# A change to a kernel

A Trainium2 kernel in Tile. Each change is traced through the code before it is run; then its result is given, and at the end why.

## The inputs

From the reference program:

~~~python
D_MODEL = 1024
BATCH = 1
SEQ = 4096
DEPTH = 1
DEC_BATCH = 8
DEC_SEQ = 8
PAST_LEN = 16384
PAGE_SIZE = 128
HEAD_DIM = 64
D_RWKV = D_MODEL // 2
D_ATTN = D_MODEL - D_RWKV
N_RWKV_HEADS = D_RWKV // HEAD_DIM
N_Q_HEADS = D_ATTN // HEAD_DIM
N_KV_HEADS = 2
Q_PER_KV = N_Q_HEADS // N_KV_HEADS
WINDOW = 128
D_DECAY_LORA = 64
D_AAA_LORA = 64
D_PLE = 256
D_SHIFT = 3 * D_RWKV + D_DECAY_LORA + D_AAA_LORA
D_KV = N_KV_HEADS * HEAD_DIM
D_IN = D_SHIFT + D_RWKV + D_ATTN + 2 * D_KV + D_ATTN
NORM_EPS = 1e-6
LNX_EPS = 64e-5
NEG_INF = -1e30
kernel_name = 'hymba_rwkv7_swa_sink_step'
_first_inputs = setup_inputs
_narrow_inputs = setup_inputs
~~~

The reference program's inputs, by name, type and shape:

~~~text
x_prompt: float32 [1, 4096, 1024]
x_sample: float32 [8, 8, 1024]
state_rwkv: float32 [1, 8, 8, 64, 64]
state_shift: float32 [1, 8, 1, 1664]
cache_k: float32 [1, 8, 128, 2, 64]
cache_v: float32 [1, 8, 128, 2, 64]
p_prompt: float32 [1, 1, 4096, 256]
p_sample: float32 [1, 8, 8, 256]
g_norm: float32 [1, 1024]
w_in: float32 [1, 1024, 3456]
mu_shift: float32 [1, 1664]
w0: float32 [1, 512]
w_dec2: float32 [1, 64, 512]
a0: float32 [1, 512]
w_a2: float32 [1, 64, 512]
k_k: float32 [1, 512]
k_a: float32 [1, 512]
r_k: float32 [1, 8, 64]
lnx_w: float32 [1, 512]
lnx_b: float32 [1, 512]
q_norm_w: float32 [1, 64]
k_norm_w: float32 [1, 64]
sinks: float32 [1, 8]
w_out: float32 [1, 1024, 1024]
g_ple: float32 [1, 1024]
w_ple_gate: float32 [1, 1024, 1024]
w_ple_proj: float32 [1, 256, 1024]
~~~

## The kernel

This version passes the check below. Parts that the changes do not touch are left out, as marked.

~~~python
import heapq
from contextlib import ExitStack
import numpy as np
import concourse.bass as bass
import concourse.tile as tile
from concourse import mybir
from concourse.masks import make_identity
from concourse._compat import with_exitstack
F32 = mybir.dt.float32
F32R = mybir.dt.float32r
F16 = mybir.dt.float16
BF16 = mybir.dt.bfloat16
I32 = mybir.dt.int32
U32 = mybir.dt.uint32
# ... lines 15 to 24 left out
GN = 2
AB = 5
SUP = 256
# ... lines 28 to 30 left out
EXP_M_HALF = 0.6065306597126334
RSQRT_MAGIC = 1597463007.0
V_MU = 0
V_W0 = 13
V_A0 = 17
V_KK = 21
V_KA = 25
V_RK = 29
V_GN = 33
V_GP = 41
# ... lines 41 to 54 stand in the diff
def shape_constants():
    r = np.arange(128)[:, None] % 64
    c = np.arange(64)[None, :]
    f = lambda m: np.broadcast_to(m, (128, m.shape[1])).astype(np.float32)
    cm = np.zeros((128, M_ALL), np.float32)
    def put(col, m):
        cm[:, col:col + m.shape[1]] = f(m)
# ... lines 62 to 70 stand in the diff
    for i, b in enumerate((1, 2, 4, 8, 16, 32)):
        put(M_LEV + 64 * i, f((r // (2 * b) == c // (2 * b)) & (r // b != c // b) & (c < r)) - eye)
    t = np.arange(SUP)[None, :]
    put(M_RST, f(t % CH != 0))
    put(M_RSTS, f(c % 8 != 0))
    put(M_IND, (np.arange(128)[:, None] // 64 == np.arange(2)[None, :]))
    put(M_BROW, f(r // 8 == np.arange(8)[None, :]))
    q = np.arange(128)[:, None]
    k = np.arange(128)[None, :]
    am = np.concatenate([k > q, k >= q, k > q % 8, np.arange(8)[None, :] <= q % 8], 1).astype(np.float32)
    return cm, am
class Pools:
    def __init__(self, by_tag, other):
        self.by_tag, self.other = by_tag, other
    def tile(self, shape, dt, tag, **kw):
        return self.by_tag.get(tag, self.other).tile(shape, dt, tag=tag, **kw)
# ... lines 87 to 107 left out
def hybrid_step(ctx: ExitStack, tc: tile.TileContext, I, O):
    nc = tc.nc
    T = I["x"].shape[0]
    NSUP = T // SUP
    NT = T // 128
    vec, act, pool, pe, sync = nc.vector, nc.scalar, nc.gpsimd, nc.tensor, nc.sync
    cst = ctx.enter_context(tc.tile_pool(name="cst", bufs=1))
    drp = ctx.enter_context(tc.tile_pool(name="drp", bufs=1, space=DRAM))
    def bc(ap, n):
        return ap.rearrange("p (a o) -> p a o", o=1).to_broadcast([ap.shape[0], ap.shape[1], n])
    def bcm(ap, n):
        return ap.rearrange("p (o a) -> p o a", o=1).to_broadcast([ap.shape[0], n, ap.shape[1]])
# ... lines 120 to 122 left out
    with tc.high_priority(offset=3000):
        sync.dma_start(vecs, I["vecs"])
    def vcol(c):
        return vecs[:, c:c + 1]
    wsl = ctx.enter_context(tc.tile_pool(name="wsl", bufs=1))
# ... lines 128 to 131 left out
    y_d = [drp.tile([SUP, 512], F32, name=f"y_d{j}") for j in range(NSUP)]
    y_d.append(drp.tile([NS, 512], F32, name="y_ds"))
    q_d = [drp.tile([128, NQ], F32, name=f"q_d{i}") for i in range(NT)]
    q_d.append(drp.tile([NS, NQ], F32, name="q_ds"))
    z_d = [drp.tile([128, DM], F32, name=f"z_d{i}") for i in range(NT)]
    z_d.append(drp.tile([NS, DM], F32, name="z_ds"))
    def together(calls, after=()):
        for i, (out, lhs, rhs) in enumerate(calls):
            ins = pe.matmul(out, lhs, rhs, start=True, stop=True)
            follow(ins, i, after)
    def alternate(a, b):
        return [x for pair in zip(a, b) for x in pair]
    def follow(ins, i, after=()):
# ... lines 145 to 150 left out
    def rsqrt_steps(tmp, x, y, scale, floor_, eps, who=""):
        p, n = x.shape[0], x.shape[1]
        xx = tmp.tile([128, 10], F32, tag="rs_x" + who, name="rs_x", bufs=2)[:p, :n]
        xh = tmp.tile([128, 10], F32, tag="rs_h" + who, name="rs_h", bufs=2)[:p, :n]
        t = tmp.tile([128, 10], F32, tag="rs_t" + who, name="rs_t", bufs=2)[:p, :n]
        a = tmp.tile([128, 10], F32, tag="rs_a" + who, name="rs_a", bufs=2)[:p, :n]
# ... lines 157 to 161 left out
        pool.tensor_scalar(xh, xx, -0.5, 0.0, ALU.mult, ALU.add)
        for it in range(3):
            pool.tensor_tensor(t, a, a, ALU.mult)
            pool.tensor_tensor(t, t, xh, ALU.mult)
            pool.tensor_scalar(t, t, 1.0, 1.5, ALU.mult, ALU.add)
            pool.tensor_tensor(y if it == 2 else a, t, a, ALU.mult)
    def rsqrt_column(tmp, x, y, scale, eps):
        p = x.shape[0]
# ... lines 170 to 176 left out
    def col_max(tmp, ps, mx, out):
        m = tmp.tile([128, 1], F32, tag="cm_m", name="cm_m", bufs=1)
        vec.tensor_reduce(m, mx, AX.X, ALU.max, apply_absolute_value=True)
        vec.tensor_scalar(m, m, 1e-30, None, ALU.max)
        ex = tmp.tile([128, 256], F32, tag="nex", name="cm_x", bufs=1)[:, 0:128]
# ... lines 182 to 184 left out
    def weight_scale(tmp, psum, mx, g, ng, col, post):
        if g is not None:
            m3 = mx.rearrange("p (g k) -> p g k", k=KT)
            vec.tensor_tensor(m3, m3, bcm(g, ng), ALU.mult)
        top = tmp.tile([128, 1], F32, tag="sw_t", name="sw_t", bufs=1)
# ... lines 190 to 192 left out
        gs = tmp.tile([128, KT], F32, tag="sw_g", name="sw_g", bufs=2)
# ... lines 194 to 200 left out
    def split(st, gs, hi, lo):
        act.activation(hi, st, AF.Copy, scale=gs)
        vec.scalar_tensor_tensor(lo, st, gs, hi, ALU.mult, ALU.subtract)
    def resident_weights(tmp, psum, W, src, groups, gcol, temp, cols, post):
        parts, S = {}, []
        for i, (a, b) in enumerate(groups):
# ... lines 207 to 210 left out
            def peak(k, d):
                if k == 0:
                    d["mx"] = tmp.tile([128, KT], F32, tag="sw_r", name="sw_r", bufs=4)
# ... lines 214 to 216 left out
            def convert(k, d, i=i, a=a, b=b):
                st, gs = d[k], d["gs"][:, k:k + 1]
                v = W[k][:, a:b].bitcast(F16)
# ... lines 220 to 226 left out
    def streamed_weights(tmp, psum, src, c0, groups, gcol, col, post, after=None):
# ... lines 228 to 237 left out
        def peak(k, g):
            if not d:
                d["mx"] = tmp.tile([128, 2 * KT], F32, tag="sw_m", name="sw_m", bufs=1)
# ... lines 241 to 249 left out
        def convert(k, g):
            a, b = groups[g]
            st = fetch(k, g)
            w = wsl.tile([128, 512], F32, tag="parts", name="parts", bufs=2).bitcast(F16)[:, 0:2 * (b - a)].rearrange(
# ... lines 254 to 256 left out
            if k % 2 == 0:
                wd[k // 2, g] = drp.tile([128, 2, 2, b - a], F16, name=f"wd{col}_{k}{g}")
# ... lines 259 to 263 left out
    def read_weights(wd, kk, g):
        n = wd[kk, g].shape[-1]
        w = ring().rearrange("p k n -> p (k n)").bitcast(F16)[:, 0:4 * n].rearrange("p (k i n) -> p k i n", k=2, i=2)
# ... lines 267 to 270 left out
    def embed_scales(tmp, psum):
        srcs = [(0, I["pT"], k, a, min(a + 512, T)) for k in range(2) for a in range(0, T, 512)]
        srcs += [(0, I["psT"], k, 0, NS) for k in range(2)]
        srcs += [(1, I["w_proj"], k, a, a + 512) for k in range(2) for a in (0, 512)]
        d, L = {}, []
        first = [min(i for i, x in enumerate(srcs) if x[0] == w) for w in range(2)] + [len(srcs)]
        def peak(i, w, src, k, a, b):
            if not d:
                d["mx"] = tmp.tile([128, 2 * KT + 8], F32, tag="sw_p", name="sw_p", bufs=1)
# ... lines 280 to 282 left out
        def scale():
            top = tmp.tile([128, 2], F32, tag="sw_q", name="sw_q", bufs=1)
# ... lines 285 to 290 left out
        for i, x in enumerate(srcs):
# ... lines 292 to 294 left out
    def phase1():
        with ExitStack() as es:
            sp = [es.enter_context(tc.tile_pool(name=f"p1{n}", bufs=2)) for n in "bcde"]
            ck = es.enter_context(tc.tile_pool(name="p1k", bufs=1))
            pg = es.enter_context(tc.tile_pool(name="p1g", bufs=1, space=PSUM))
            pw = es.enter_context(tc.tile_pool(name="p1w", bufs=1, space=PSUM))
            pm = es.enter_context(tc.tile_pool(name="p1m", bufs=2, space=PSUM))
            pi = es.enter_context(tc.tile_pool(name="p1i", bufs=2, space=PSUM))
            pc = es.enter_context(tc.tile_pool(name="p1h", bufs=1, space=PSUM))
            py = es.enter_context(tc.tile_pool(name="p1y", bufs=1, space=PSUM))
            cm = ck.tile([128, M_END], F32, name="cm")
            sync.dma_start(cm, I["masks"][:, 0:M_END])
# ... lines 307 to 326 stand in the diff
            vec.tensor_scalar(dv[:, 17:21], vecs[:, V_A0:V_A0 + 4], 0.5, None, ALU.mult)
            vec.tensor_scalar(dv[:, 21:25], vecs[:, V_KA:V_KA + 4], 0.5, None, ALU.mult)
# ... lines 329 to 341 stand in the diff
            sync.dma_start(lnb, I["lnx_b"])
            shin = ck.tile([128, NFB, 8], F32, name="shin")
            sync.dma_start(shin, I["shift"])
            carry = ck.tile([128, NFB], F32, name="carry")
            pool.memset(carry, 0.0)
# ... lines 347 to 353 stand in the diff
            for a in range(M_END, M_ALL, 512):
                b = min(a + 512, M_ALL)
                t = sb.tile([128, 512], F32, tag="z", name="mt")
                sync.dma_start(t[:, 0:b - a], I["masks"][:, a:b])
                vec.tensor_copy(cm16[:, a - M_END:b - M_END], t[:, 0:b - a])
            LAST = {}
            D1 = (0, 10, 12, 14)
            def temp1(i, k):
                if i > 1 and k < KT - 1:
                    return None
                if i == 0:
                    tag, bufs = ("AR", AB) if k < AB else ("UV", 3)
                else:
                    tag, bufs = ("TM", "LA")[k // 4] if i == 1 else "Ar", 4
                return sb.tile([128, 512], F32, tag=tag, name="wt", bufs=bufs)
            steps1, W1 = resident_weights(sb, mps, WS, I["w_in"], G1, V_GN, temp1, D1, 1.0 / XS)
            steps2, wdq = streamed_weights(sb, mps, I["w_in"], DSH, G2, V_GN, 2, 1.0 / XS)
            steps3, wdz = streamed_weights(sb, mps, I["w_in"], DSH + NQ, G3, V_GN, 4, 1.0 / XS)
            steps4, wdo = streamed_weights(sb, mps, I["w_out"], 0, G3, None, 6, 0.5, LAST)
            steps5, wdg = streamed_weights(sb, mps, I["w_gate"], 0, G3, V_GP, 8, 1.0 / XS, LAST)
# ... lines 374 to 380 left out
            def group_tile(u, key, shape, bufs):
                g = GD.setdefault(u // GN, {})
                if key not in g:
                    g[key] = sb.tile(shape, F32, tag=key, name=key, bufs=bufs)
# ... lines 385 to 391 left out
            NEXT = dict(zip(ORDER, ORDER[1:]))
            units = [(j, p) for j in range(NSUP + 1) for p in range(4)]
            UD = {}
            SD = {}
            def info(j):
                smp = j == NSUP
                return smp, (NS if smp else SUP), (1 if smp else 4)
            def x_tok(j, h):
                smp, n, nch = info(j)
                n = NS if smp else 128
                if j == ORDER[0]:
                    xt = sb.tile([128, 256], F32, tag="krv"[h % 3], name="xtok", bufs=3)[:n]
                else:
                    xt = sb.tile([128, 256], F32, tag="xtok", name="xtok", bufs=XT)[:n]
                r0 = 0 if smp else j * SUP + 128 * (h // 4)
                sync.dma_start(xt, I["xs" if smp else "x"][r0:r0 + n, 256 * (h % 4):256 * (h % 4) + 256])
                SD.setdefault(j, {})["x", h] = xt
            def x_feat(j, k):
                smp, n, nch = info(j)
                xf = sb.tile([128, 2, SUP], F32, tag="xf", name="xf", bufs=2)[:, :, :n]
                src = I["xsT"] if smp else I["xT"][:, j * SUP:(j + 1) * SUP]
                sync.dma_start(xf, src[128 * k:128 * k + 256].rearrange("(k p) t -> p k t", p=128))
                SD.setdefault(j, {})["xf", k] = xf
            def x_stats(j):
                L = []
                smp, n, nch = info(j)
                d = SD.setdefault(j, {})
                np_ = NS if smp else 128
                nh = 1 if smp else 2
                ss2 = sb.tile([128, 2, 4], F32, tag="ss2", name="ss2")[:np_, :nh]
                ss = sb.tile([128, 2], F32, tag="ss", name="ss")[:np_, :nh]
                def sq(h):
                    act.activation(d["x", h], d["x", h], AF.Square, accum_out=ss2[:, h // 4, h % 4:h % 4 + 1])
# ... lines 425 to 428 left out
                rs = sb.tile([128, 2], F32, tag="rs", name="rs")[:np_, :nh]
                def rstd():
                    vec.tensor_reduce(ss, ss2, AX.X, ALU.add)
                    rsqrt_steps(sb, ss, rs, 1.0 / DM, None, 1e-6)
                L.append((3.0, rstd))
                def spread():
                    ps = pg.tile([128, SUP], F32, tag="g", name="rb_ps")
                    for h in range(nh):
                        ex = sb.tile([128, 128], F32, tag="rex", name="rex", bufs=1)
                        vec.tensor_copy(ex[:np_], rs[:, h:h + 1].to_broadcast([np_, 128]))
                        pe.transpose(ps[:, h * 128:h * 128 + np_], ex[:np_], ident[:np_, :np_])
                    rb = sb.tile([128, SUP], F32, tag="rb", name="rb", bufs=1)[:, :n]
                    act.activation(rb, ps[:, :n], AF.Copy, scale=XS)
                    d["rb"] = rb
                L.append((1.0, spread))
                return L
            def x_split(j, k):
                smp, n, nch = info(j)
                d = SD[j]
                xf, rb = d["xf", k], d["rb"]
                t, bufs = ("s", 4) if smp else ("", XB)
                xh = sb.tile([128, 2, n], F16, tag="xh" + t, name="xh", bufs=bufs)
                xl = sb.tile([128, 2, n], F16, tag="xl" + t, name="xl", bufs=bufs)
                vec.tensor_tensor(xf, xf, bcm(rb, 2), ALU.mult)
                act.activation(xh, xf, AF.Copy)
                vec.tensor_tensor(xl, xf, xh, ALU.subtract)
                for i in range(2):
                    d["xh", k + i], d["xl", k + i] = xh[:, i], xl[:, i]
                if k + 4 < KT:
                    x_feat(j, k + 4)
            def gemm(j, blk, fin):
                smp, n, nch = info(j)
                st = {}
                def part(k):
                    if k == 0:
                        st["ps"] = pg.tile([128, SUP], F32, tag="g", name="g_ps")[:, :n]
                    xh, xl = SD[j]["xh", k], SD[j]["xl", k]
                    pos = 0 if blk == 12 else 3 * (blk % 4) + (2, 1, 3)[blk // 4]
                    grp = max(pos - 1, 0) // 3
                    wh, wl = W1[k, grp]
                    c = 128 * pos - G1[grp][0]
                    cs = slice(c, c + 128)
                    ps = st["ps"]
                    pe.matmul(ps, wh[:, cs], xh, start=k == 0, stop=False)
                    pe.matmul(ps, wh[:, cs], xl, start=False, stop=False)
                    LAST["g"] = pe.matmul(ps, wl[:, cs], xh, start=False, stop=k == KT - 1)
# ... lines 475 to 480 left out
            def shift(j, blk, ps, out):
                smp, n, nch = info(j)
# ... lines 483 to 485 left out
                act.activation(out, ps, AF.Copy, scale=om)
                if smp:
                    pv = ps.rearrange("p (b t) -> p b t", t=8)
                    ov = out.rearrange("p (b t) -> p b t", t=8)
                    vec.scalar_tensor_tensor(ov[:, :, 1:8], pv[:, :, 0:7], mud, ov[:, :, 1:8], ALU.mult, ALU.add)
                    vec.scalar_tensor_tensor(ov[:, :, 0], shin[:, blk, :], mu, ov[:, :, 0], ALU.mult, ALU.add)
                    act.activation(shin[:, blk, :], pv[:, :, 7], AF.Copy, scale=d1)
                else:
                    vec.scalar_tensor_tensor(out[:, 1:n], ps[:, 0:n - 1], mud, out[:, 1:n], ALU.mult, ALU.add)
                    vec.scalar_tensor_tensor(out[:, 0:1], carry[:, blk:blk + 1], mu, out[:, 0:1], ALU.mult, ALU.add)
                    act.activation(carry[:, blk:blk + 1], ps[:, n - 1:n], AF.Copy, scale=d1)
# ... lines 497 to 510 stand in the diff
                        shift(j, blk, ps, t)
# ... lines 512 to 525 stand in the diff
                    act.activation(ta, ps2, AF.Tanh, scale=0.5, bias=dcol(17 + p))
                    d["L"], d["ta"] = th, ta
                    pool.tensor_scalar(th, th, -0.5 * EXP_M_HALF, -0.5 * EXP_M_HALF, ALU.mult, ALU.add)
                L = gemm(j, 12, lora)
                for p in range(4):
                    L += gemm(j, 4 + p, fin(p, "k", 4 + p))
                    L.append((0.0, lambda p=p: dec(p)))
                    L += gemm(j, p, fin(p, "r", p))
                    last = gemm(j, 8 + p, fin(p, "v", 8 + p))
                    L += last
                return L
            def stage_w(j):
                halves = [(j, 0), (j, 1)] + ([(NSUP, 0)] if j == ORDER[0] else [])
                L = []
                def part(k, i, g, st):
                    jj, h = halves[i]
                    d, m = SD[jj], NS if jj == NSUP else 128
                    if k == 0:
                        st["ps"] = pw.tile([128, 512], F32, tag="w", name="w_ps")[:m, :st["n"]]
                    if i == 0 and k % 2 == 0:
                        st["w", k // 2] = read_weights(wdq if g < 2 else wdz, k // 2, g % 2)
                    xh, xl = d["xh", k][:, 128 * h:128 * h + m], d["xl", k][:, 128 * h:128 * h + m]
# ... lines 548 to 550 left out
                    for x, i in ((xh, 0), (xl, 0), (xh, 1)):
                        for a in range(0, st["n"], c):
                            pe.matmul(st["ps"][:, a:a + c], x, w[:, k % 2, i, a:a + c], start=k == 0 and x is xh and i == 0 and a == 0, stop=k == KT - 1 and i == 1 and a + c == st["n"])
                def fin(i, g, st):
# ... lines 555 to 557 left out
                    if g < 2:
                        act.activation(z, st["ps"], AF.Copy, scale=dsc[:m, 2:3])
                    else:
                        act.activation(z, st["ps"], AF.Tanh, scale=dsc[:m, 5:6])
                        vec.scalar_tensor_tensor(z, z, 1.0, st["ps"], ALU.add, ALU.mult)
                    act.dma_start((q_d if g < 2 else z_d)[i][:, a:b], z)
                for g, (a, b) in enumerate(G2 + G3):
                    st = {"n": b - a}
                    for i, (jj, h) in enumerate(halves):
# ... lines 567 to 576 left out
            def stage_c(u):
                j, p = units[u]
                smp, n, nch = info(j)
                d = UD[u]
                nb = 8 if smp else 4
                sg = n // nb
                hw = NS if smp else 128
                nh = 1 if smp else 2
# ... lines 585 to 587 left out
                def s1():
                    sq = sb.tile([128, SUP], F32, tag="fc", name="sq", bufs=2)[:, :n]
# ... lines 590 to 592 left out
                    vec.tensor_tensor_scan(lw, rsts if smp else rst, lw, 0.0, ALU.mult, ALU.add)
# ... lines 594 to 603 left out
                def s3():
# ... lines 605 to 613 left out
                    f = sb.tile([128, SUP], F32, tag="fc", name="fac", bufs=2)[:, :n]
# ... lines 615 to 618 left out
                def s3a():
                    d["k2"] = sb.tile([128, SUP], F32, tag="k2", name="k2", bufs=1)[:, :n]
                L.append((0.0, s3a))
                L.append((1.0, s3))
                def s4():
                    AR = sb.tile([128, 4, 2, CH], F32, tag="AR", name="AR", bufs=AB)
                    BK = sb.tile([128, 4, 2, CH], F32, tag="BK", name="BK", bufs=3)
                    d["AR"], d["BK"] = AR, BK
                    if smp:
# ... lines 628 to 634 left out
                    for q in range(2):
                        qs = slice(64 * q, 64 * q + 64)
                        d["w_ab"].append(pool.tensor_tensor(bk[1 - q][qs], c_seg(d["k2"])[qs], c_seg(d["L"])[qs], ALU.mult))
                    vec.scalar_tensor_tensor(d["r"], d["r"], vcol(V_RK + p), d["k2"], ALU.mult, ALU.mult)
                L.append((1.0, s4))
                def s5():
                    ex = sb.tile([128, 256], F32, tag="nex", name="nex", bufs=1).rearrange(
# ... lines 642 to 644 left out
                    ps = pm.tile([128, SUP], F32, tag="m", name="nb_ps")
# ... lines 646 to 650 left out
                def s6():
                    vec.tensor_tensor(d["ta"], d["ta"], d["k"], ALU.mult)
                    d["w_ab"].append(vec.tensor_tensor(d["art"], c_seg(d["k"]), d["P"][:, :, 0:sg], ALU.mult))
                    for q in range(2):
                        qs = slice(64 * q, 64 * q + 64)
                        d["w_ab"].append(vec.tensor_tensor(d["bk"][q][qs], c_seg(d["ta"])[qs], c_seg(d["L"])[qs], ALU.mult))
                L.append((1.0, s6))
                def s8():
# ... lines 659 to 661 left out
                    bo = group_tile(u, "bo", [128, GN, nch], 3)
                    for q in range(2):
                        os_ = slice(64 - 64 * q, 128 - 64 * q)
                        for h in range(min(nch, 2)):
                            act.activation(bo[os_, h::2], pb[64 * h:64 * h + 64, :nh, q], AF.Copy)
                    d["bo"] = bo
                L.append((1.0, s8))
                def s9():
# ... lines 670 to 674 left out
                    if smp:
                        d["s0"] = (UV.rearrange("p c q f -> p (c q f)")[:, 128:512].rearrange("p (b v) -> p b v", v=64),
                                   d["AR"][:, 1])
                        src = I["srwkv"][p].rearrange("p (b v) -> p b v", v=64)
                        sync.dma_start(d["s0"][0], src[:, 0:6])
                        sync.dma_start(d["s0"][1], src[:, 6:8])
                    for q in range(2):
                        os_ = slice(64 - 64 * q, 128 - 64 * q)
                        for r in range(min(nch, 2)):
                            act.activation(UV[os_, r:nch:2, q, :],
                                                      ps[64 * r:64 * r + 64, :nh, 64 * q:64 * q + 64], AF.Copy)
                L.append((1.0, s9))
                return L
            HALF = [slice(0, 64), slice(64, 128)]
            def stage_d(g):
                us = [g * GN + i for i in range(GN)]
                j = units[us[0]][0]
                smp, n, nch = info(j)
                ds = [UD[u] for u in us]
                d = GD[g]
                nb = GN * nch
                L = []
                def a0():
                    for e in ds:
                        e["LA"] = sb.tile([128, 2, 4, 64], F32, tag="LA", name="LA", bufs=4)
                        e["Ar"] = sb.tile([128, 2, 4, 64], F32, tag="Ar", name="Ar", bufs=4)
                    d["Nf"] = nf[1 if smp else 0]
                L.append((0.0, a0))
                def with_states(e):
                    ps = pi.tile([128, 8, 2, 8], F32, tag="i", name="x_ps")
                    AR = e["AR"]
                    for b in range(8):
                        sv = e["s0"][0][:, b] if b < 6 else e["s0"][1][:, b - 6]
                        for qs in HALF:
                            pe.matmul(ps[qs, b], sv[qs], AR[qs, 0, :, 8 * b:8 * b + 8], start=True, stop=True)
                    act.activation(AR[:, 2].rearrange("p i (b t) -> p b i t", t=8), ps, AF.Copy)
                if smp:
                    for e in ds:
                        L.append((0.5, lambda e=e: with_states(e)))
                def tmat(i):
                    e = ds[i]
                    pss = [pi.tile([128, 4, 128], F32, tag="i", name="t_ps") for q in range(2)]
# ... lines 717 to 729 stand in the diff
                            act.activation(e["LA"][qs, q], e["AR"][qs, :, 0, :], AF.Copy)
                for i in range(GN):
                    L.append((1.76, lambda i=i: tmat(i)))
                def m0():
                    Nf = d["Nf"][:, :nb]
                    M = d["M"] = mbd[:, :, :nb]
                    for q, hs in enumerate(HALF):
                        own = slice(64 * q, 64 * q + 64)
                        act.activation(M[hs, 0, :, own], Nf[hs], AF.Copy)
                        vec.tensor_tensor(M[hs, 1, :, own], Nf[hs], M[hs, 0, :, own], ALU.subtract)
                    DG = sb.tile([128, 2, GN * 4, 64], F16, tag="DG", name="DG", bufs=2)[:, :, :nb]
                    vec.tensor_tensor(DG[:, 1], Nf, bcm(mg1, nb), ALU.mult)
                    d["DG"] = DG
                L.append((1.2, m0))
                def tmt(e):
                    ps = pm.tile([128, 4, 128], F32, tag="m", name="bk_ps")
                    for c in range(nch):
                        pe.transpose(ps[:, c, :], e["BK"][:, c].rearrange("p a t -> p (a t)"), ident)
                    e["TM"] = sb.tile([128, 4, 2, 64], F32, tag="TM", name="TM", bufs=4)
                    act.activation(e["TM"][:, :nch].rearrange("p c q f -> p c (q f)"), ps[:, :nch], AF.Copy)
                for e in ds:
                    L.append((0.45, lambda e=e: tmt(e)))
                def mm(ps, lhs, rhs, fixed=False):
                    return [(ps[hs, m, :], lhs[hs, m, :], rhs[hs] if fixed else rhs[hs, m, :])
                            for m in range(nb) for hs in HALF]
                def mmd(ps, part, rhs):
                    together([(ps[:, m, :], d["M"][:, part, m], rhs(m)) for m in range(nb)])
                def mm2(ps, lhs1, lhs2, rhs, after):
                    i = 0
                    for m in range(nb):
                        for lhs, first in ((lhs1, True), (lhs2, False)):
                            for hs in HALF:
                                follow(pe.matmul(ps[hs, m, :], lhs[hs, m, :], rhs[hs, m, :], start=first, stop=not first),
# ... lines 763 to 766 left out
                def f16t(tag, bufs):
                    return sb.tile([128, GN * 4, 64], F16, tag=tag, name=tag, bufs=bufs)[:, :nb]
                def lev1():
                    ps = psn()
                    mmd(ps, 0, lambda m: eye16)
                    vec.tensor_tensor(d["DG"][:, 0], ps, bcm(msk[1], nb), ALU.mult)
                L.append((0.6, lev1))
                def levz(b):
# ... lines 775 to 777 left out
                    vec.tensor_tensor(Z, ps, bcm(msk[b], nb), ALU.mult)
                    d["Z"] = Z
                def levd(b):
                    DG, Z = d["DG"], d["Z"]
                    DN = sb.tile([128, 2, GN * 4, 64], F16, tag="DG", name="DG", bufs=2)[:, :, :nb]
                    p0, p1 = psn("dg_ps"), psn("dg_ps")
                    together(alternate(mm(p1, Z, DG[:, 1]), mm(p0, DG[:, 1], Z)))
                    act.activation(DN[:, 0], p0, AF.Copy)
                    act.activation(DN[:, 1], p1, AF.Copy)
                    d["DG"] = DN
                levels = (2, 4) if smp else (2, 4, 8, 16, 32)
# ... lines 789 to 792 left out
                def lastd():
# ... lines 794 to 796 left out
                    act.activation(d["D6"], ps, AF.Copy)
                L.append((0.6, lastd))
                def nz():
# ... lines 800 to 805 left out
                    vec.tensor_tensor(Zf, ps, bcm(mfin, nb), ALU.mult)
                    d["Zf"] = Zf
                L.append((1.2, nz))
                def lastg():
                    ps = psn()
                    together(mm(ps, d["D6"], eye16, fixed=True))
                    d["G6"], d["Zh"], d["Zl"] = f16t("G6", 1), f16t("Z", 3), f16t("Zl", 1)
                    d["w_z"] = [act.activation(d["G6"], ps, AF.Copy)]
                    act.activation(d["Zh"], d["Zf"], AF.Copy)
                    d["w_z"].append(vec.tensor_tensor(d["Zl"], d["Zf"], d["Zh"], ALU.subtract))
                L.append((0.6, lastg))
                def ng():
# ... lines 818 to 820 left out
                    act.activation(G, ps, AF.Copy)
# ... lines 822 to 824 left out
            def stage_e(g):
                us = [g * GN + i for i in range(GN)]
                j = units[us[0]][0]
                smp, n, nch = info(j)
# ... lines 829 to 832 left out
                nb = GN * nch
                L = []
                UV, G, P = d["UV"], d["G"], d["Pe"]
                def y0():
                    d["yc"] = sb.tile([128, GN * 4, 64], F32, tag="yc", name="yc", bufs=1)[:, :nb]
                    d["y"] = d["yc"].rearrange("p (i c) f -> p i c f", c=nch)
                    d["ybank"] = py.tile([128, 2, 2, GN, 64], F32, tag="y", name="y_ps")
                    for q, hs in enumerate(HALF):
                        if smp:
                            pool.memset(UV[hs, :, 0, q], 0.0)
                        else:
                            d["w_uv"] = [act.activation(UV[hs, :, 0, q], S[sg][hs], AF.Copy)]
# ... lines 845 to 847 left out
                def u0(c):
                    ps = chunk_ps("u0_ps")
                    together([(ps[hs, i], e["LA"][:, q, c], UV[:, i, c, q])
                              for i, e in enumerate(ds) for q, hs in enumerate(HALF)], d["w_uv"])
                    us_ = sb.tile([128, GN, 64], F32, tag="us", name="us", bufs=1)
                    act.activation(us_, ps, AF.Copy)
                    d["us"] = us_
                def u1(c):
                    ps = chunk_ps("u1_ps")
                    d["yps"] = d["ybank"][:, c % 2]
                    together(alternate([(ps[hs, i], G[hs, i * nch + c, :], d["us"][hs, i])
                                        for i in range(GN) for hs in HALF],
                                       [(d["yps"][HALF[1 - q], 0, i], e["AR"][hs, c, 1, :], UV[hs, i, c, q])
                                        for i, e in enumerate(ds) for q, hs in enumerate(HALF)]))
                    for q, hs in enumerate(HALF):
                        d["w_uv"] = [act.activation(UV[hs, :, c, q], ps[hs], AF.Copy)]
                def st_(c):
                    ps = chunk_ps("s_ps")
                    together(alternate([(ps[hs, i], e["TM"][:, c, q], UV[:, i, c, q])
                                        for i, e in enumerate(ds) for q, hs in enumerate(HALF)],
                                       [(d["yps"][HALF[1 - q], 1, i], e["Ar"][:, q, c], UV[:, i, c, q])
                                        for i, e in enumerate(ds) for q in range(2)]), d["w_uv"])
                    t = sb.tile([128, GN, 64], F32, tag="sp", name="sp", bufs=1)
                    vec.tensor_tensor(t, ps, S[sg], ALU.add)
                    if c + 1 < nch:
                        for q, hs in enumerate(HALF):
                            d["w_uv"] = [vec.tensor_tensor(UV[hs, :, c + 1, q], t[hs], bc(P[hs, :, c], 64), ALU.mult)]
# ... lines 875 to 877 left out
                def yy(c):
                    act.activation(d["y"][:, :, c], d["yps"][:, 0], AF.Copy)
                    vec.tensor_tensor(d["y"][:, :, c], d["y"][:, :, c], d["yps"][:, 1], ALU.add)
                def sample(i):
                    e, p = ds[i], pairs[i]
                    LA, Ar, AR, BK, TM = (e[x] for x in ("LA", "Ar", "AR", "BK", "TM"))
# ... lines 884 to 886 left out
                    for q in range(2):
                        pe.matmul(ps[HALF[q]], LA[:, q, 0], uv[:, 0, q], start=True, stop=False)
                    for q in range(2):
                        qs, X = HALF[q], AR[HALF[q], 2]
                        pe.matmul(ps[qs], X[:, 0], ident[qs, qs], start=False, stop=True)
# ... lines 892 to 933 left out
                def n2():
# ... lines 935 to 938 left out
                    rs = sb.tile([128, GN * 4], F32, tag="yrs", name="yrs")[:, :nb]
# ... lines 940 to 942 left out
                def n3():
# ... lines 944 to 946 left out
                    for q in range(2):
                        os_ = HALF[1 - q]
# ... lines 949 to 954 left out
                    for i, p in enumerate(pairs):
                        cs, ms = slice(64 * p, 64 * p + 64), slice(i * nch, i * nch + nch)
# ... lines 957 to 1014 left out
            for j in ORDER:
                smp = j == NSUP
# ... lines 1017 to 1051 left out
    def phase_b():
        with ExitStack() as es:
            sp = [es.enter_context(tc.tile_pool(name=f"p2{n}", bufs=2)) for n in "naoh"]
# ... lines 1055 to 1057 left out
            class One:
                def tile(self, shape, dt, name):
                    return sp[0].tile(shape, dt, name=name, bufs=1)
            ck = One()
# ... lines 1062 to 1134 left out
            def stage_n(i):
# ... lines 1136 to 1138 left out
                def ssq():
                    sq = sb.tile([128, 640], F32, tag="sq", name="sq", bufs=1)[:n]
                    act.activation(sq, d["qkv"][:, 0:640], AF.Square)
                    ss = sb.tile([128, 16], F32, tag="ss", name="ss")[:n, :10]
# ... lines 1143 to 1199 left out
                def f():
                    d["qT"] = sb.tile([128, 8, 128], F16, tag="qT", name="qT")
                    sync.dma_start_transpose(out=d["qT"], in_=d["q16"].rearrange("p h a d -> p (h a d)"))
                    d["kT"] = sb.tile([128, 2, 2, 128], F16, tag="kT", name="kT", bufs=3)
                    sync.dma_start_transpose(out=d["kT"].rearrange("p g h t -> p (g h) t"),
                                             in_=d["k16"].rearrange("p g h a d -> p (g h a d)"))
# ... lines 1206 to 1221 left out
                        pp = pq.tile([128, 4, 128], F32, tag="sp", name="sp_ps")
# ... lines 1223 to 1288 left out
            def stage_s():
# ... lines 1290 to 1293 left out
                def kv():
# ... lines 1295 to 1307 left out
                    qs = sb.tile([128, 8, 4, 8], F32, tag="Pc", name="qs")
# ... lines 1309 to 1340 left out
                def pv():
# ... lines 1342 to 1359 left out
                    os_ = wsl.tile([128, 512], F32, tag="prep", name="osm", bufs=2)[:, 0:256].rearrange("p (b t) -> p b t", t=64)
# ... lines 1361 to 1383 left out
            def gemm(get, nk, n, L, fin):
                st = {}
                def part(k):
                    if k == 0:
                        st["ps"] = pg.tile([128, 512], F32, tag="g", name="g_ps")[:n]
                    h, l, wh, wl = get(k)
                    pe.matmul(st["ps"], h, wh, start=k == 0, stop=False)
                    pe.matmul(st["ps"], h, wl, start=False, stop=False)
                def low(k):
                    h, l, wh, wl = get(k)
# ... lines 1394 to 1401 left out
            def stage_o(i):
# ... lines 1403 to 1425 left out
                def fin(c):
                    def f(ps):
                        cs = slice(512 * c, 512 * c + 512)
                        if c == 0:
                            d["h"] = sb.tile([128, DM], F32, tag="h", name="h")[:n]
                        vec.scalar_tensor_tensor(d["h"][:, cs], ps, d["od"], d["x"][:, cs], ALU.mult, ALU.add)
                        if c == 1:
                            ss = sb.tile([128, 2], F32, tag="hs", name="hs")[:n, :1]
                            sq = sb.tile([128, DM], BF16, tag="sh", name="hsq")[:n]
                            act.activation(sq, d["h"], AF.Square, accum_out=ss)
                            rs = sb.tile([128, 2], F32, tag="hr", name="hr")[:n, :1]
                            rsqrt_column(sb, ss, rs, 1.0 / DM / XS / XS, 1e-6 / XS / XS)
                            d["th"], d["tl"] = split(d["h"], rs, n)
                            psplit()
# ... lines 1440 to 1443 left out
            def stage_h(i):
# ... lines 1445 to 1448 left out
                    def f(ps):
                        d["g", c] = sb.tile([128, 512], F32, tag="gt", name="gt")[:n]
                        act.activation(d["g", c], ps, AF.Tanh, scale=dsc[:n, 9:10])
                    return f
                def ple(c):
                    def f(ps):
                        cs = slice(512 * c, 512 * c + 512)
                        t = d["g", c]
                        vec.scalar_tensor_tensor(t, t, 1.0, ps, ALU.add, ALU.mult)
                        vec.scalar_tensor_tensor(t, t, dsc[:n, 18:19], d["h"][:, cs], ALU.mult, ALU.add)
                        dst = O["ys"] if i == NT else O["y"][i * 128:(i + 1) * 128]
                        sync.dma_start(dst[:, cs], t)
# ... lines 1461 to 1483 left out
def build(nc, shapes_in, shapes_out):
    I = {k: nc.dram_tensor(f"in_{k}_dram", s, F32, kind="ExternalInput").ap() for k, s in shapes_in.items()}
# ... lines 1486 to 1551 left out
~~~

## The check

Each version is built for the chip and then run in the instruction-level simulator with its race detector on. The run must end, and the outputs must be finite and agree with the reference within bounds. A version can fail by a data race, a semaphore race, a deadlock, NaN or inf, wrong values, a read of memory that it has not written, or a refusal by the build. The simulator fills memory that was never written with NaN and refuses most reads of bytes that still belong to an earlier tile. Tile gives a tile its slot at its first write; tiles of one tag take their slots in the order in which the code first writes them, while other ready work may be reordered; a deadlock over slots is found when the kernel is built.

## Change 1, to the kernel above

~~~diff
--- before.py
+++ after.py
@@ -41,14 +41,16 @@
 V_QN = 49
 NVEC = 50
 M_LR = 0
-M_LRS = 128
-M_EYE = 256
-M_FIN = 320
-M_G1 = 384
-M_IND = 448
+M_LRS = 64
+M_IND = 128
 M_BROW = M_IND + 2
 M_END = M_BROW + 8
-M_LEV = M_END
+M_LRU = M_END
+M_LRSU = M_LRU + 64
+M_EYE = M_LRSU + 64
+M_FIN = M_EYE + 64
+M_G1 = M_FIN + 64
+M_LEV = M_G1 + 64
 M_RST = M_LEV + 6 * 64
 M_RSTS = M_RST + SUP
 M_ALL = M_RSTS + NS
@@ -62,9 +64,9 @@
     eye = f(r == c)
     seg = f(r // 8 == c // 8)
     put(M_LR, f(r < c))
-    put(M_LR + 64, f(r <= c))
+    put(M_LRU, f(r <= c))
     put(M_LRS, f(r < c) * seg)
-    put(M_LRS + 64, f(r <= c) * seg)
+    put(M_LRSU, f(r <= c) * seg)
     put(M_EYE, eye)
     put(M_FIN, f(c < r) - eye)
     put(M_G1, f((r // 2 == c // 2) & (r < c)) - eye)
@@ -307,20 +309,18 @@
             cm16 = ck.tile([128, M_ALL - M_END], F16, name="cm16")
             def mk(c, w=64):
                 return cm[:, c:c + w]
-            mlr, mlrs = mk(M_LR, 128), mk(M_LRS, 128)
-            eye, mfin, mg1 = mk(M_EYE), mk(M_FIN), mk(M_G1)
             mk16 = lambda c, w: cm16[:, c - M_END:c - M_END + w]
+            mlr, mlrs = (mk(M_LR), mk16(M_LRU, 64)), (mk(M_LRS), mk16(M_LRSU, 64))
+            eye16, mfin, mg1 = mk16(M_EYE, 64), mk16(M_FIN, 64), mk16(M_G1, 64)
             msk = {b: mk16(M_LEV + 64 * i, 64) for i, b in enumerate((1, 2, 4, 8, 16, 32))}
             rst, rsts = mk16(M_RST, SUP), mk16(M_RSTS, NS)
             ind2, brow = mk(M_IND, 2), mk(M_BROW, 8)
             nf = [ck.tile([128, GN * (4 if i == 0 else 1), 64], F32, name=f"nf{i}") for i in range(2)]
             for t in nf:
                 pool.memset(t, 0.0)
-                vec.tensor_tensor(t, t, bcm(eye, t.shape[1]), ALU.subtract)
+                vec.tensor_tensor(t, t, bcm(eye16, t.shape[1]), ALU.subtract)
             mbd = ck.tile([128, 2, GN * 4, 128], F16, name="mbd")
             pool.memset(mbd, 0.0)
-            eye16 = ck.tile([128, 64], F16, name="eye16")
-            vec.tensor_copy(eye16, eye)
             dv = ck.tile([128, 42], F32, name="dv")
             vec.tensor_scalar(dv[:, 0:13], vecs[:, V_MU:V_MU + 13], -1.0, 1.0, ALU.mult, ALU.add)
             vec.tensor_scalar(dv[:, 13:17], vecs[:, V_W0:V_W0 + 4], 0.5, None, ALU.mult)
@@ -329,13 +329,14 @@
             vec.tensor_scalar(dv[:, 25:29], vecs[:, V_KA:V_KA + 4], -0.5, 1.0, ALU.mult, ALU.add)
             def dcol(c):
                 return dv[:, c:c + 1]
-            wlh = ck.tile([128, 512], F32R, name="wlh")
-            wll = ck.tile([128, 512], F32R, name="wll")
-            wl = sp[0].tile([128, 512], F32, tag="z", name="wl")
-            sync.dma_start(wl[0:64], I["w_dec2"])
-            sync.dma_start(wl[64:128], I["w_a2"])
-            act.activation(wlh, wl, AF.Copy)
-            vec.tensor_tensor(wll, wl, wlh.bitcast(F32), ALU.subtract)
+            wlr = []
+            for x in ("w_dec2", "w_a2"):
+                w2 = ck.tile([128, 512], F32R, name=x)
+                wl = sp[0].tile([128, 512], F32, tag="z", name="wl")
+                sync.dma_start(wl[0:64], I[x])
+                act.activation(w2[0:64], wl[0:64], AF.Copy)
+                vec.tensor_tensor(w2[64:128], wl[0:64], w2[0:64].bitcast(F32), ALU.subtract)
+                wlr.append(w2)
             lnw = ck.tile([128, 256], F32, name="lnw")
             sync.dma_start(lnw, I["lnx_w"])
             lnb = ck.tile([128, 256], F32, name="lnb")
@@ -347,7 +348,7 @@
             G1 = [(0, 512), (512, 896), (896, 1280), (1280, DSH)]
             G2 = [(0, 384), (384, NQ)]
             mps = lambda: pm.tile([128, 128], F32, tag="m", name="cm_ps")
-            tags = [("z sw_m sw_t sw_g sw_r sw_p sw_q cm_m rex xtok xf ss2 ss rs rb xh xl xhs xls rs_x rs_h rs_t rs_a lor t1 t2", sp[0]),
+            tags = [("z sw_m sw_t sw_g sw_r sw_p sw_q cm_m rex xtok xf ss2 ss rs rb xh xl xhs xls rs_x rs_h rs_t rs_a t10 t11 t20 t21", sp[0]),
                     ("k r v L ta fc nk rs_xc rs_hc rs_tc rs_ac k2 P nex", sp[1]),
                     ("BK DG Z D6 Zf G6 Zl", sp[2])]
             sb = Pools({t: p for names, p in tags for t in names.split()}, sp[3])
@@ -497,14 +498,19 @@
             def stage_b(j):
                 smp, n, nch = info(j)
                 def lora(ps):
-                    lr = sb.tile([128, SUP], F32, tag="lor", name="lor", bufs=1)[:, :n]
+                    lr = sb.tile([128, SUP], F32, tag="nex", name="lor", bufs=1)[:, :n]
                     shift(j, 12, ps, lr)
                     act.activation(lr[0:64], lr[0:64], AF.Tanh)
-                    t1 = sb.tile([128, SUP], F32R, tag="t1", name="t1", bufs=1)[:, :n]
-                    t2 = sb.tile([128, SUP], F32R, tag="t2", name="t2", bufs=1)[:, :n]
-                    act.activation(t1, lr, AF.Copy)
-                    vec.tensor_tensor(t2, lr, t1.bitcast(F32), ALU.subtract)
-                    SD[j]["lor"] = t1, t2
+                    SD[j]["lor"] = []
+                    for i, hs in enumerate((slice(0, 64), slice(64, 128))):
+                        t1 = sb.tile([128, SUP], F32R, tag=f"t1{i}", name="t1", bufs=1)[:, :n]
+                        t2 = sb.tile([128, SUP], F32R, tag=f"t2{i}", name="t2", bufs=1)[:, :n]
+                        os_ = slice(64 - 64 * i, 128 - 64 * i)
+                        act.activation(t1[hs], lr[hs], AF.Copy)
+                        act.activation(t1[os_], lr[hs], AF.Copy)
+                        vec.tensor_tensor(t2[hs], lr[hs], t1[hs].bitcast(F32), ALU.subtract)
+                        vec.tensor_tensor(t2[os_], lr[hs], t1[hs].bitcast(F32), ALU.subtract)
+                        SD[j]["lor"].append((t1, t2))
                 def fin(p, key, blk):
                     def f(ps):
                         t = sb.tile([128, SUP], F32, tag=key, name=key, bufs=3)[:, :n]
@@ -512,14 +518,13 @@
                         UD.setdefault(4 * j + p, {})[key] = t
                     return f
                 def dec(p):
-                    t1, t2 = SD[j]["lor"]
                     d = UD[4 * j + p]
                     ps = pm.tile([128, SUP], F32, tag="m", name="d_ps")[:, :n]
                     ps2 = pm.tile([128, SUP], F32, tag="m", name="a_ps")[:, :n]
                     cs = slice(p * 128, p * 128 + 128)
-                    for i, (w, t) in enumerate(((wlh, t1), (wlh, t2), (wll, t1))):
-                        for o, hs in ((ps, slice(0, 64)), (ps2, slice(64, 128))):
-                            pe.matmul(o, w[hs, cs], t[hs], start=i == 0, stop=i == 2)
+                    for o, w, ts in zip((ps, ps2), wlr, SD[j]["lor"]):
+                        for i, t in enumerate(ts):
+                            pe.matmul(o, w[:, cs], t, start=i == 0, stop=i == 1)
                     th = sb.tile([128, SUP], F32, tag="L", name="L")[:, :n]
                     act.activation(th, ps, AF.Tanh, scale=0.5, bias=dcol(13 + p))
                     ta = sb.tile([128, SUP], F32, tag="ta", name="ta")[:, :n]
@@ -717,13 +722,13 @@
                     together([(pss[q][:, c, :], e["BK"][qs, c].rearrange("p a t -> p (a t)"),
                                e["AR"][qs, c].rearrange("p a t -> p (a t)"))
                               for c in range(nch) for q, qs in reversed(list(enumerate(HALF)))], e["w_ab"])
-                    mk_ = mlrs if smp else mlr
+                    mk0, mk1 = mlrs if smp else mlr
                     for q, qs in enumerate(HALF):
                         os_, ps = HALF[1 - q], pss[q]
-                        vec.copy_predicated(d["Nf"][qs, i * nch:(i + 1) * nch], bcm(mk_[qs, 0:64].bitcast(U32), nch),
+                        vec.copy_predicated(d["Nf"][qs, i * nch:(i + 1) * nch], bcm(mk0[qs].bitcast(U32), nch),
                                             ps[qs, :nch, 0:64])
-                        vec.tensor_tensor(e["LA"][os_, q, :nch], ps[os_, :nch, 0:64], bcm(mk_[os_, 0:64], nch), ALU.mult)
-                        vec.tensor_tensor(e["Ar"][:, q, :nch], ps[:, :nch, 64:128], bcm(mk_[:, 64:128], nch), ALU.mult)
+                        vec.tensor_tensor(e["LA"][os_, q, :nch], ps[os_, :nch, 0:64], bcm(mk0[os_], nch), ALU.mult)
+                        vec.tensor_tensor(e["Ar"][:, q, :nch], ps[:, :nch, 64:128], bcm(mk1, nch), ALU.mult)
                         if smp:
                             pool.memset(e["LA"][qs, q, :nch], 0.0)
                         else:
~~~

### Trace

1. The diff in order.
 - Mask offsets: `M_LRS` 128→64, `M_IND` 448→128. `M_EYE`, `M_FIN` and `M_G1` move above `M_END`, and `M_LRU` and `M_LRSU` are new.
 - `shape_constants`: the inclusive masks go to `M_LRU` and `M_LRSU`.
 - Phase 1 masks: `eye`, `mfin`, `mg1` and the inclusive masks become fp16 views of `cm16`. The separate `eye16` tile and its copy go. The `nf` setup reads `eye16`.
 - `wlh`/`wll` become two stacked tiles, `wlr`, through tag "z".
 - Tags: `lor t1 t2` become `t10 t11 t20 t21`.
 - `lora`: `lr` takes tag "nex", and four F32R tiles replace two.
 - `dec`: four matmuls with K=128 replace six with K=64.
 - `tmat`: `mk_` becomes `mk0, mk1`.

2. Offsets. `M_LR`=0..64, `M_LRS`=64..128, `M_IND`=128, `M_BROW`=130, `M_END`=138. Then `M_LRU`=138, `M_LRSU`=202, `M_EYE`=266, `M_FIN`=330, `M_G1`=394, `M_LEV`=458, `M_RST`=842, `M_RSTS`=1098. `NS` is DEC_BATCH·DEC_SEQ = 64, so `M_ALL`=1162. The old `M_END` was 458, so `M_LEV` and everything after it keeps its column. No two `put` calls overlap. This closes.

3. The conversion loop `range(M_END, M_ALL, 512)`: trip one is a=138, b=650; trip two is a=650, b=1162. Both are 512 wide and fit `t` of [128, 512]. The fp16 destinations are `cm16[:, 0:512]` and `[:, 512:1024]`, and `cm16` is 1024 wide. There is no overrun. The values 0, 1 and −1 are exact in fp16.

4. Who writes the bytes of each moved view before its first read? `eye16 = mk16(M_EYE, 64)` is `cm16[:, 128:192]`. Its first read is `vec.tensor_tensor(t, t, bcm(eye16, t.shape[1]), ALU.subtract)`, in the loop `for t in nf`. The writer of columns 128..192 is `vec.tensor_copy(cm16[:, a - M_END:b - M_END], t[:, 0:b - a])` on trip a=138. That loop stands after `sb = Pools(...)`, well below the `nf` loop.

5. Could another write to `cm16` stand between its creation and that read? The printed lines run without a gap: `cm` and its DMA, `cm16 = ck.tile(...)`, `mk`, `mk16`, the view definitions, the two `nf` tiles, then `pool.memset(t, 0.0)` and the subtract. None writes `cm16`. Before the change the subtract read `eye` from `cm`, which `sync.dma_start(cm, I["masks"][:, 0:M_END])` had already filled.

6. Could scheduling put the copy first? Dependencies follow the order in which the code issues accesses. The subtract comes first, so no read-after-write edge runs from the later copy to it. The later copy is instead a write after a read, which holds it behind the subtract. Both are on VectorE as well. The tile also has no slot before its first write, and this read precedes that write. So the read meets unwritten bytes on every schedule.

7. What would the values do if the read ran? For both tiles (nf0 with 8 blocks, nf1 with 2), 0 minus NaN is NaN. `copy_predicated` replaces only entries where `r < c`, so the diagonal and the other triangle would keep NaN into `M` and `DG`. The illegal read itself comes before any of that.

8. Other moved masks. `mfin`, `mg1`, `mlr[1]`, `mlrs[1]` and the `eye16` operand of `mmd` are read inside stage D closures, whose issue stands after the conversion loop. `mk0` stays fp32 in `cm`, so `mk0[qs].bitcast(U32)` still has 64 columns. Multiplying an fp32 PSUM input by an fp16 SBUF mask has one PSUM input, which is legal. These close.

9. `wlr` operands. `w2[0:64]` gets the rounded high part. `w2[64:128]` gets `wl[0:64]` minus `w2[0:64]`. Both SBUF inputs start at partition 0, so their quadrants match, as the Trainium skill's VectorE page asks (two SBUF inputs in different quadrants can hang). `wl[64:128]` is neither written nor read. All 128 rows of `w2` are written. This closes.

10. `lora`. For i=0, `hs`=0:64 and `os_`=64:128; for i=1 they swap. `t1[hs]` and `t1[os_]` both hold high(lr[hs]), and `t2` both halves hold the remainder. The inputs `lr[hs]` and `t1[hs]` start in the same quadrant in each subtract (0 for i=0, 2 for i=1). Every partition of all four tiles is written before `dec`.

11. `dec`. `w2` stacks wh over wl. With `t1` the sum over K=128 is wh·th + wl·th; with `t2` it adds wh·tl + wl·tl. This is the old three terms plus a tiny fourth. `zip((ps, ps2), wlr, ...)` pairs w_dec2 with rows 0:64 and w_a2 with rows 64:128, as before. Each output has one start and one stop in its own PSUM tile. The values hold.

12. Is there a slot cycle through "nex" with bufs=1? `lr` is last read by the four subtracts and copies in the same closure, and it waits on nothing later in the tag. Its 256 columns match the other users of the tag. `t10` to `t21` with bufs=1 are last read by `dec(3)` of one j, as the old pair was. No cycle appears in the printed lines.

13. Space per partition: `cm` −1280 B, `cm16` +640, `eye16` −128, `lor` −1024, and the four t tiles against two +2048. The net is +256 B before padding. The full total cannot be formed because many tiles are left out, so no refusal follows from this.

14. Weighing. The mask layout, the stacked LoRA product and the `tmat` masks all hold. The certain fault is the early one of steps 4 to 6: the `nf` setup subtracts `eye16`, a view of `cm16`, before any instruction has written `cm16`. It stands in straight-line setup code, so it is met ahead of any NaN in an output. The forecast is a failure on a read of memory that was never written. A NaN reported first is the less likely form of the same fault.

Verdict before the run: it reads memory that it has not written, or goes out of bounds (chance of passing: 3 in 100).

### Result

The version read memory that it had not written, or went out of bounds.

~~~text
RuntimeError: Attempt to read data for sbuf tensor cm16_197 (id: 18) accessed memory that's uninitialized
~~~

## Trying a fix

Steps 4 to 6 found it: cm16_197 is the tile `cm16`, and its uninitialized bytes are columns 128 to 191, read as `eye16` by the `nf` subtract. The subtract has to follow the conversion loop; no other printed read of `cm16` precedes that loop.

~~~diff
--- before.py
+++ after.py
@@ -319,5 +319,4 @@
             for t in nf:
                 pool.memset(t, 0.0)
-                vec.tensor_tensor(t, t, bcm(eye16, t.shape[1]), ALU.subtract)
             mbd = ck.tile([128, 2, GN * 4, 128], F16, name="mbd")
             pool.memset(mbd, 0.0)
@@ -358,4 +357,6 @@
                 sync.dma_start(t[:, 0:b - a], I["masks"][:, a:b])
                 vec.tensor_copy(cm16[:, a - M_END:b - M_END], t[:, 0:b - a])
+            for t in nf:
+                vec.tensor_tensor(t, t, bcm(eye16, t.shape[1]), ALU.subtract)
             LAST = {}
             D1 = (0, 10, 12, 14)
~~~

The first conversion trip writes `cm16[:, 0:512]`, so the moved subtract reads an initialized identity and still precedes stage D's use of `nf`. No tile is added, so the space total stays. The remaining risk is a second fault that the early read hid, in the stacked LoRA tiles, the shared tag `nex` or a left-out reader; steps 8 to 12 hold on the printed lines, so passing is likely. Chance of passing: 88 in 100.

The patched version passed the check.

The run confirms that the patch cures the fault: the read now depends on the conversion copy. It tests the whole version in the simulator, and the patched version was not run on a chip. The patch gives up only the early place of the subtract, which now waits for the conversion of its columns; every mask view stays. The subtract has to follow only the first trip's copy, which writes columns 128 to 191, and not the whole loop. Moving the whole `nf` loop below the conversion loop would serve as well.

## Why change 1 failed

Most reads of a tile need an earlier-issued write of the same bytes, because a dependency that Tile draws from the accesses can point back only to what the code has already issued. The check's statement makes a read of memory that the version has not written a failure. Before the change the subtract read `eye` from `cm`, which its DMA had already been issued to fill. By the code a chip would be harmed: whatever `cm16` held would be subtracted into `nf`, and `copy_predicated` replaces only entries where r < c.

The trace in hindsight. The forecast was right, and by the real cause. Steps 4 to 6 decided it, and the result confirms the order in steps 7 and 14: the read is refused before any NaN shows in an output. The recount gives `M_ALL` = 1162, two trips of 512, and a net of −1280 + 640 − 128 − 1024 + 2048 = +256 B. Step 12 rested partly on left-out lines, and step 13 could not form the total. The patched version passed with the mask layout, the stacked LoRA tiles and the "nex" slot unchanged, so those doubts close as far as the build and the simulator go.

To carry over. When a constant moves from a tile loaded at once to a view of a tile filled later, find each reader of that name, in setup code as in later closures, and check that the fill of the bytes it reads is issued before it.
